# A change to a kernel

A Trainium2 kernel in Tile. Each change is traced through the code before it is run; then its result is given, and at the end why.

## The inputs

From the reference program:

~~~python
D_MODEL = 2048
BATCH = 1
SEQ = 512
DEPTH = 1
D_MIX = D_MODEL
GLA_HEADS = 4
GLA_DK = 64
GLA_DV = 128
GLA_GATE_RANK = 16
GLA_GATE_NORMALIZER = 16.0
HGRN_HEADS = 4
HGRN_DK = 128
HGRN_DV = 128
MLA_HEADS = 8
MLA_Q_RANK = 512
MLA_KV_RANK = 512
MLA_NOPE = 128
MLA_ROPE = 64
MLA_DV = 128
ROPE_THETA = 10000.0
D_FF = -(-8 * D_MODEL // (3 * 256)) * 256
CHUNK = 64
Q_BLOCK = 128
EPS = 1e-6
IN_SIZES = (
    GLA_HEADS * GLA_DK,
    GLA_HEADS * GLA_DK,
    GLA_HEADS * GLA_DV,
    GLA_GATE_RANK,
    GLA_HEADS * GLA_DV,
    HGRN_HEADS * HGRN_DK,
    HGRN_HEADS * HGRN_DK,
    HGRN_HEADS * HGRN_DV,
    HGRN_HEADS * HGRN_DV,
    MLA_Q_RANK,
    MLA_KV_RANK,
    MLA_ROPE,
)
D_IN = sum(IN_SIZES)
kernel_name = "hybrid_gla_hgrn2_mla_sandwich_trunk"
_first_inputs = setup_inputs
_narrow_inputs = setup_inputs
~~~

The reference program's inputs, by name, type and shape:

~~~text
x: float32 [1, 512, 2048]
positions: int32 [1, 512]
attn_pre_norm: float32 [1, 2048]
w_in: float32 [1, 2048, 4688]
gla_gate_w2: float32 [1, 16, 256]
gla_gate_b: float32 [1, 256]
gla_out_norm: float32 [1, 128]
hgrn_lb_logits: float32 [1, 512]
hgrn_out_norm: float32 [1, 128]
mla_q_norm: float32 [1, 512]
mla_wq_b: float32 [1, 512, 1536]
mla_kv_norm: float32 [1, 512]
mla_wkv_b: float32 [1, 512, 2048]
mla_out_norm: float32 [1, 1024]
w_out: float32 [1, 2048, 2048]
attn_post_norm: float32 [1, 2048]
ffn_pre_norm: float32 [1, 2048]
w_gate: float32 [1, 2048, 5632]
w_up: float32 [1, 2048, 5632]
w_down: float32 [1, 5632, 2048]
ffn_post_norm: float32 [1, 2048]
~~~

## The kernel

This version passes the check below. Parts that the changes do not touch are left out, as marked.

~~~python
from contextlib import ExitStack
import numpy as np
import concourse.bass as bass
import concourse.tile as tile
from concourse import mybir
F32 = mybir.dt.float32
F32R = mybir.dt.float32r
I32 = mybir.dt.int32
U8 = mybir.dt.uint8
AF = mybir.ActivationFunctionType
ALU = mybir.AluOpType
PSUM = bass.MemoryType.PSUM
P = 128
S = 512
D = 2048
KT = D // P
DFF = 5632
FT = DFF // P
EPS = 1e-6
NTT = S // P
NU = 62
NMIX = 15
NEXT = 22
NR = 3
NHU = 30
NEA = 8
NPRE = 26
NUNIT = FT
NLAST = 6
NPOOL = 16
NWARM = 8
LEVELS = (64, 32, 16, 8, 4, 2, 1)
O_GQ, O_GK, O_GV, O_GLOW, O_GOUT = 0, 256, 512, 1024, 1040
O_HQ, O_HF, O_HI, O_HOUT = 1552, 2064, 2576, 3088
O_QC, O_KVC, O_KPE = 3600, 4112, 4624
C_PRE, C_POST, C_FFN = 0, 16, 32
C_MQ, C_MKV, C_MO = 48, 52, 56
C_GO, C_HO, C_LB, C_GB = 64, 65, 66, 70
C_INVF, C_SGN = 72, 73
NCC = 74
TWO_PI = 2.0 * np.pi
M23 = float(1.5 * 2 ** 23)
M34 = float(1.5 * 2 ** 34)
def _bits12(v):
    m, e = np.frexp(v)
    return float(np.ldexp(np.floor(m * 4096.0), e - 12))
CW1 = _bits12(TWO_PI)
CW2 = _bits12(TWO_PI - CW1)
CW3 = float(np.float32(TWO_PI - CW1 - CW2))
class Net:
    def __init__(self, tc, t, out):
        self.tc = tc
        self.nc = tc.nc
        self.t = t
        self.out = out
        self.uid = 0
    def nm(self, s):
        self.uid += 1
        return f"{s}{self.uid}"
    def u(self, dt=F32):
        return self.U.tile([P, 512], dt, tag="u", name=self.nm("u"))
    def mx(self, dt=F32):
        return self.M.tile([P, 512], dt, tag="m", name=self.nm("m"))
    def sm(self, n=4, dt=F32):
        return self.C.tile([P, 8], dt, tag="small", name=self.nm("sm"), bufs=20)[:, :n]
    def acc(self):
        return self.PA.tile([P, 512], F32, tag="acc", name=self.nm("acc"))
    def aux(self):
        return self.PX.tile([P, 512], F32, tag="aux", name=self.nm("aux"))
    def hp(self, off=40000):
        return self.tc.high_priority(off)
    def wload(self, src, n=1024):
        st = self.R.tile([P, 1024], F32, tag="ws", name=self.nm("ws"), bufs=NR)[:, :n]
        self.nc.sync.dma_start(st, src)
        return st
    def whi(self, st, n=1024):
        h = self.R.tile([P, 1024], F32R, tag="wh", name=self.nm("wh"), bufs=NR)[:, :n]
        self.nc.scalar.activation(h, st, AF.Copy)
        return h
    def wlo(self, st, h, n=1024, pool=0):
        nc = self.nc
        lo = self.R.tile([P, 1024], F32R, tag="wl", name=self.nm("wl"), bufs=NR)[:, :n]
        d = n - pool
        nc.vector.tensor_tensor(lo[:, :d], st[:, :d], h[:, :d], op=ALU.subtract)
        if pool:
            nc.gpsimd.tensor_tensor(lo[:, d:], st[:, d:], h[:, d:], op=ALU.subtract)
        return lo
    def wsplit(self, src, n=1024):
        with self.hp():
            st = self.wload(src, n)
            h = self.whi(st, n)
            return h, self.wlo(st, h, n)
    def mm3(self, ps, ah, al, bh, bl, start, stop):
        mm = self.nc.tensor.matmul
        mm(ps, lhsT=ah, rhs=bh, start=start, stop=False)
        mm(ps, lhsT=ah, rhs=bl, start=False, stop=False)
        mm(ps, lhsT=al, rhs=bh, start=False, stop=stop)
    def split(self, src, hi=None, lo=None, alloc=None):
        alloc = alloc or self.u
        hi = alloc(F32R) if hi is None else hi
        lo = alloc(F32R) if lo is None else lo
        self.nc.scalar.activation(hi, src, AF.Copy)
        self.nc.vector.tensor_tensor(lo, src, hi, op=ALU.subtract)
        return hi, lo
    def gemm_fm(self, w, blk, xs, evac, ps=None):
        nk = len(xs)
        ps = ps or [self.acc(), self.acc()]
        for kc in range(nk // 4):
            wh, wl = self.wsplit(w[blk, kc])
            for k4 in range(4):
                k = kc * 4 + k4
                xh, xl = xs[k]
                for c in range(2):
                    sl = slice(k4 * 256 + c * P, k4 * 256 + (c + 1) * P)
                    self.mm3(ps[c], wh[:, sl], wl[:, sl], xh, xl, k == 0, k == nk - 1)
        with self.hp():
            for c in range(2):
                evac(c, ps[c])
    def gemm_tm(self, w, blk, xs, evac):
        nk = len(xs)
        ps = [self.acc() for _ in range(NTT)]
        for kc in range(nk // 2):
            wh, wl = self.wsplit(w[blk, kc])
            for k2 in range(2):
                k = kc * 2 + k2
                xh, xl = xs[k]
                ws = slice(k2 * 512, (k2 + 1) * 512)
                for tt in range(NTT):
                    ts = slice(tt * P, (tt + 1) * P)
                    self.mm3(ps[tt], xh[:, ts], xl[:, ts], wh[:, ws], wl[:, ws],
                             k == 0, k == nk - 1)
        with self.hp():
            for tt in range(NTT):
                evac(tt, ps[tt])
    def rstd(self, ss, n, cols, eng=None):
# ... lines 136 to 146 left out
        for _ in range(3):
            eng.tensor_tensor(w, y, y, op=ALU.mult)
            eng.tensor_tensor(w, w, v, op=ALU.mult)
            if eng is nc.vector:
                eng.scalar_tensor_tensor(y, w, 1.5, y, op0=ALU.add, op1=ALU.mult)
            else:
                eng.tensor_scalar(w, w, 1.5, None, op0=ALU.add)
                eng.tensor_tensor(y, y, w, op=ALU.mult)
        return y
    def colsum(self, sqs, ps=None):
        ps = self.aux()[:, :NTT] if ps is None else ps
        for tt in range(NTT):
            for i, sq in enumerate(sqs):
                self.nc.tensor.matmul(ps[:, tt:tt + 1], lhsT=sq[:, tt * P:(tt + 1) * P],
                                      rhs=self.one, start=i == 0, stop=i == len(sqs) - 1)
        return ps
    def bcast(self, r):
        ps = self.aux()
        for tt in range(NTT):
            self.nc.tensor.matmul(ps[:, tt * P:(tt + 1) * P],
                                  lhsT=r[:, tt:tt + 1].broadcast_to([P, P]),
                                  rhs=self.ident, start=True, stop=True)
        return ps
    def colrms(self, sqs, n):
        return self.rstd(self.colsum(sqs), n, NTT)
    def run(self, ctx):
        tc, nc, t = self.tc, self.nc, self.t
        E = ctx.enter_context
        self.C = E(tc.tile_pool(name="cst", bufs=1))
        self.R = E(tc.tile_pool(name="ring", bufs=1))
        self.U = E(tc.tile_pool(name="uni", bufs=NU))
        self.PA = E(tc.tile_pool(name="pacc", bufs=4, space=PSUM))
        self.PX = E(tc.tile_pool(name="paux", bufs=4, space=PSUM))
        nc.scalar.preload_act_table_set("natural_log_exp_and_others")
        self.consts()
        with tc.tile_pool(name="mix", bufs=NMIX) as self.M:
            c = lambda shape, dt, name: self.M.tile(shape, dt, name=name, bufs=1)
# ... lines 184 to 190 left out
        with tc.tile_pool(name="ec", bufs=1, reuse_waits="tile") as self.EC:
            self.wout()
        with tc.tile_pool(name="ext", bufs=NEXT, reuse_waits="tile") as self.M:
            self.down()
    def consts(self):
        nc, t = self.nc, self.t
        c = lambda shape, dt, name: self.C.tile(shape, dt, name=name)
        self.col = c([P, NCC], F32, "col")
        with self.hp():
            nc.sync.dma_start(self.col, t["cols"])
        self.ident = c([P, P], F32, "ident")
        self.one = c([P, 1], F32, "one")
        nc.gpsimd.memset(self.one, 1.0)
        self.lmask = c([P, 7 * 64], U8, "lmask")
    def g(self, i):
        return self.col[:, i:i + 1]
    def load_xk(self, k):
        nc, t = self.nc, self.t
        with self.hp():
            st = self.mx()
            nc.sync.dma_start(st, t["xT"][k])
            xh, xl = self.u(F32R), self.u(F32R)
            nc.scalar.activation(xh, st, AF.Copy, scale=self.g(C_PRE + k))
            nc.vector.scalar_tensor_tensor(xl, st, self.g(C_PRE + k), xh,
                                           op0=ALU.mult, op1=ALU.subtract)
            self.x.append((xh, xl))
        if k == 0:
            self.xss = st
            nc.scalar.activation(st, st, AF.Square)
        else:
            nc.scalar.activation(st, st, AF.Square)
            (nc.vector if k % 2 else nc.gpsimd).tensor_tensor(self.xss, self.xss, st, op=ALU.add)
    def wfirst(self, src):
        nc = self.nc
        r = [self.R.tile([P, 1024], dt, tag=tag, name=self.nm(tag), bufs=NR)
             for dt, tag in ((F32, "ws"), (F32R, "wh"), (F32R, "wl"))]
        for k in range(4):
            st, h, lo = (v[:, k * 256:(k + 1) * 256] for v in r)
            if k == 0:
                self.load_xk(0)
            with self.hp():
                nc.sync.dma_start(st, src[:, k * 256:(k + 1) * 256])
                nc.scalar.activation(h, st, AF.Copy)
                nc.vector.tensor_tensor(lo, st, h, op=ALU.subtract)
            if k:
                self.load_xk(k)
        return r[1], r[2]
    def first_blocks(self, w, evac):
# ... lines 239 to 243 left out
        for i in range(NWARM):
            nc.tensor.matmul(wp, lhsT=wz[:, :P], rhs=wz, start=True, stop=True)
        ps = [[self.acc(), self.acc()] for _ in range(2)]
        for kc in range(KT // 4):
            for b in range(2):
                if kc == 0 and b == 0:
                    wh, wl = self.wfirst(w[b, kc])
                else:
                    wh, wl = self.wsplit(w[b, kc])
                if b == 1 and kc < 3:
                    for k in range(kc * 4 + 4, kc * 4 + 8):
                        self.load_xk(k)
                for k4 in range(4):
                    k = kc * 4 + k4
                    xh, xl = self.x[k]
                    for c in range(2):
                        sl = slice(k4 * 256 + c * P, k4 * 256 + (c + 1) * P)
                        self.mm3(ps[b][c], wh[:, sl], wl[:, sl], xh, xl, k == 0, k == KT - 1)
        nc.sync.dma_start(self.ident, t["ident"])
        self.rx = self.C.tile([P, NTT], F32, name="rx")
# ... lines 264 to 275 left out
    def mixer(self):
        nc, t = self.nc, self.t
        wf, wt = t["wf"], t["wt"]
        def scaled(dst, fn=None, mul=None):
            def ev(c, ps):
                o = self.u()
                dst.append(o)
                if mul is None:
                    nc.vector.tensor_tensor(o, ps, self.rbx, op=ALU.mult)
                else:
                    nc.vector.scalar_tensor_tensor(o, ps, mul, self.rbx,
                                                   op0=ALU.mult, op1=ALU.mult)
                if fn is not None:
                    nc.scalar.activation(o, o, fn)
            return ev
        def tokmaj(dst, fn=AF.Copy):
            def ev(tt, ps):
                o = self.u()
                dst.append(o)
                nc.scalar.activation(o, ps, fn, scale=self.rx[:, tt:tt + 1])
            return ev
        hf, hq, hi, gk, gq, gv, qc, kvc = ([] for _ in range(8))
# ... lines 298 to 304 left out
        def hgrn(h):
            k, b = self.hgrn_prep(h, hf[h])
            yield
            yield from self.gla_group(hq[h], k, b, 1.0, [(hi, h, 0, P, 4 + h)], done)
        def gla(p):
            b = self.gla_prep(p, kpe)
            yield
            yield from self.gla_group(gq[p], gk[p], b, 1.0 / 16.0,
                                      [(gv, 2 * p, 0, 64, 2 * p),
                                       (gv, 2 * p + 1, 64, 128, 2 * p + 1)], done)
        def weave(*gens):
            gens = list(gens)
            while gens:
                for g in list(gens):
                    if next(g, 0) == 0:
                        gens.remove(g)
# ... lines 321 to 346 left out
        qn = [self.split(x) for x in qc]
        def finish():
            for idx, o, r in done:
                sg = gates[2 + idx // 4]
                hs = slice(idx % 4 * P, (idx % 4 + 1) * P)
                for c in range(NTT):
                    cs = slice(c * P, (c + 1) * P)
                    nc.vector.scalar_tensor_tensor(o[:, cs], o[:, cs], r[:, c:c + 1],
                                                   sg[c][:, hs], op0=ALU.mult, op1=ALU.mult)
                y[idx] = o
# ... lines 357 to 363 left out
    def prep_lb(self):
        nc = self.nc
        lg = self.col[:, C_LB:C_LB + 4]
        c = lambda n: self.C.tile([P, 4], F32, name=n)
# ... lines 368 to 379 left out
    def softlog(self, src, bias=0.0):
        nc = self.nc
        l = self.mx()
        nc.scalar.activation(l, src, AF.Abs, bias=bias)
        nc.scalar.activation(l, l, AF.Exp, scale=-1.0)
        nc.scalar.activation(l, l, AF.Ln, bias=1.0)
        return l
    def scan(self, lg):
        b = self.mx()
        self.nc.vector.tensor_tensor_scan(b, self.rmask, lg, 0.0, op0=ALU.mult, op1=ALU.add)
        return b
    def hgrn_prep(self, h, x):
        nc = self.nc
        l = self.softlog(x)
        nc.vector.scalar_tensor_tensor(x, x, 0.0, l, op0=ALU.min, op1=ALU.subtract)
        nc.vector.tensor_scalar(x, x, self.lbc[:, h:h + 1], None, op0=ALU.add)
        l2 = self.softlog(x, self.lbn[:, h:h + 1])
        nc.vector.scalar_tensor_tensor(l, x, self.lba[:, h:h + 1], l2, op0=ALU.max, op1=ALU.add)
        b = self.scan(l)
        nc.scalar.activation(x, l, AF.Exp)
        nc.vector.tensor_scalar(x, x, -1.0, 1.0, op0=ALU.mult, op1=ALU.add)
        return x, b
    def low80(self):
        nc, t = self.nc, self.t
        ps = self.acc()
        for kc in range(2):
            wh, wl = self.wsplit(t["w80"][kc], 640)
            for k8 in range(8):
                k = kc * 8 + k8
                sl = slice(k8 * 80, (k8 + 1) * 80)
                self.mm3(ps[:80, :], wh[:, sl], wl[:, sl], *self.x[k], k == 0, k == KT - 1)
        o = self.u()
        with self.hp():
            nc.vector.tensor_tensor(o[:80], ps[:80], self.rbx[:80], op=ALU.mult)
        return o
    def gla_prep(self, p, low):
        nc = self.nc
        ps = self.aux()
        nc.tensor.matmul(ps, lhsT=self.w2[64:80, p * P:(p + 1) * P], rhs=low[64:80, :],
                         start=True, stop=True)
        z = self.mx()
        nc.scalar.activation(z, ps, AF.Identity, bias=self.g(C_GB + p))
        l = self.softlog(z)
        nc.vector.scalar_tensor_tensor(z, z, 0.0, l, op0=ALU.min, op1=ALU.subtract)
        return self.scan(z)
    def gla_group(self, q, k, b, esc, heads, done):
# ... lines 426 to 428 left out
        A = []
        for (_, _, p0, p1, _) in heads:
# ... lines 431 to 442 left out
        for li, s in enumerate(LEVELS):
# ... lines 444 to 448 left out
            dv = v3(d)
            nc.vector.tensor_tensor(dv[:, :, 1, :], bv[:, :, 1, :], ref, op=ALU.subtract)
            if s > 1:
                nc.vector.tensor_tensor(dv[:, :, 0, :], ref, bv[:, :, 0, :], op=ALU.subtract)
                nc.scalar.activation(d, d, AF.Exp, scale=esc)
                kt = kts[li % 2]
            else:
                nc.scalar.activation(dv[:, :, 1, :], dv[:, :, 1, :], AF.Exp, scale=esc)
                kt = k
            if li < 2:
                nc.gpsimd.tensor_tensor(kt, k, d, op=ALU.mult)
            elif s > 1:
                nc.gpsimd.tensor_tensor(v3(kt)[:, :, 0, :], v3(k)[:, :, 0, :], dv[:, :, 0, :],
                                        op=ALU.mult)
            m = P - s
# ... lines 464 to 478 left out
            else:
                qt = self.M.tile([P, 256], F32, tag="qt", name=self.nm("qt"), bufs=4)
# ... lines 481 to 490 left out
            for hi in range(nh):
                av = A[hi][:m].rearrange("p (c n t s) -> p c n t s", c=NTT, t=2, s=s)[:, :, :, 1, :]
                nc.vector.copy_predicated(av, mk, pv[hi])
            yield
        n3 = 3 * P
        e = self.mx()
# ... lines 497 to 499 left out
        nc.vector.tensor_tensor(d.rearrange("p (c i) -> p c i", c=NTT)[:, :3, :],
                                bv[:, :3, P - 1:P].broadcast_to([P, 3, P]), bv[:, :3, :],
                                op=ALU.subtract)
        nc.scalar.activation(d[:, :n3], d[:, :n3], AF.Exp, scale=esc)
        nc.gpsimd.tensor_tensor(d[:, :n3], d[:, :n3], k[:, :n3], op=ALU.mult)
        yield
        eb = self.sm(4)
        nc.vector.tensor_copy(eb, e.rearrange("p (c i) -> p c i", c=NTT)[:, :, P - 1])
        nc.gpsimd.tensor_tensor(e[:, P:], e[:, P:], q[:, P:], op=ALU.mult)
        ps = self.aux()
        for c in range(3):
            nc.tensor.transpose(ps[:, c * P:(c + 1) * P], d[:, c * P:(c + 1) * P], self.ident)
        kt = self.mx()
        nc.scalar.copy(kt[:, :n3], ps[:, :n3])
        ps = self.aux()
        for c in range(3):
# ... lines 516 to 520 left out
        for c in range(1, 3):
            nc.vector.scalar_tensor_tensor(st[:, c * P:(c + 1) * P], st[:, (c - 1) * P:c * P],
                                           eb[:, c:c + 1], ps[:, c * P:(c + 1) * P],
                                           op0=ALU.mult, op1=ALU.add)
        yield
        res = []
        ss = self.sm(NTT * nh)
        for hi, (v, vh, p0, p1, idx) in enumerate(heads):
# ... lines 529 to 536 left out
            o = (q, k)[hi]
            nc.scalar.copy(o, ps)
            sq = self.mx()
            nc.scalar.activation(sq, o, AF.Square)
# ... lines 541 to 547 left out
    def rope_tables(self):
# ... lines 549 to 551 left out
        V = nc.vector
# ... lines 553 to 555 left out
        V.tensor_scalar(n, r, float(np.float32(1.0 / TWO_PI)), M23, op0=ALU.mult, op1=ALU.add)
        V.tensor_scalar(n, n, M23, None, op0=ALU.subtract)
        V.tensor_scalar(nh, n, M34, None, op0=ALU.add)
        V.tensor_scalar(nh, nh, M34, None, op0=ALU.subtract)
        nl = self.mx()
        V.tensor_tensor(nl, n, nh, op=ALU.subtract)
        for a, cw in ((nh, CW1), (nl, CW1), (nh, CW2), (nl, CW2), (n, CW3)):
            V.scalar_tensor_tensor(r, a, -cw, r, op0=ALU.mult, op1=ALU.add)
        V.tensor_scalar(r, r, 3.1415925, -3.1415925, op0=ALU.min, op1=ALU.max)
        self.cosT, self.sinT = self.u(), self.u()
        nc.scalar.activation(self.sinT, r, AF.Sin, scale=self.g(C_SGN))
        nc.scalar.activation(r, r, AF.Sin, scale=0.5)
        nc.scalar.activation(r, r, AF.Square)
        V.tensor_scalar(self.cosT, r, -2.0, 1.0, op0=ALU.mult, op1=ALU.add)
    def rope(self, x, p1, y):
        nc = self.nc
        xs = self.mx()
        for b in range(0, p1, 64):
            nc.scalar.copy(xs[b:b + 32], x[b + 32:b + 64])
            nc.scalar.copy(xs[b + 32:b + 64], x[b:b + 32])
        nc.gpsimd.tensor_tensor(xs[:p1], xs[:p1], self.sinT[:p1], op=ALU.mult)
        nc.vector.tensor_tensor(y[:p1], x[:p1], self.cosT[:p1], op=ALU.mult)
        nc.vector.tensor_tensor(y[:p1], y[:p1], xs[:p1], op=ALU.add)
    def rope_k(self, low):
        nc = self.nc
        y = self.mx()
        self.rope(low, 64, y)
        nc.scalar.copy(y[64:128], y[0:64])
        self.split(y, self.kph, self.kpl)
    def lat_norm(self, xs, c0):
        nc = self.nc
        sqs = []
        for x in xs:
            sq = self.mx()
            nc.scalar.activation(sq, x, AF.Square)
            sqs.append(sq)
        for i in (0, 2):
            nc.vector.tensor_tensor(sqs[i], sqs[i], sqs[i + 1], op=ALU.add)
        nc.vector.tensor_tensor(sqs[0], sqs[0], sqs[2], op=ALU.add)
        ps = self.bcast(self.colrms(sqs[:1], 512))
        for i, x in enumerate(xs):
            nc.vector.scalar_tensor_tensor(x, x, self.g(c0 + i), ps, op0=ALU.mult, op1=ALU.mult)
    def mla(self, qn, kvn, y):
        nc, t = self.nc, self.t
        mm = nc.tensor.matmul
        scale = (128 + 64) ** -0.5
        ssum = self.u()
        hd = {}
        vs, ropes = {}, {}
        def prep(h):
            if h % 4 == 0:
                vs[h // 4] = v = []
                def ev_v(tt, ps):
                    o = self.u()
                    nc.scalar.copy(o, ps)
                    v.append(o)
                self.gemm_tm(t["wkvv"], h // 4, kvn, ev_v)
            if h % 2 == 0:
                ps = self.acc()
                wh, wl = self.wsplit(t["wqr"][h // 2], 512)
                for k in range(4):
                    sl = slice(k * P, (k + 1) * P)
                    self.mm3(ps, wh[:, sl], wl[:, sl], *qn[k], k == 0, k == 3)
                with self.hp():
                    x = self.mx()
                    nc.scalar.copy(x, ps)
                    yy = self.mx()
                    self.rope(x, P, yy)
                    ropes[h], ropes[h + 1] = ra, rb = self.u(F32R), self.u(F32R)
                    nc.scalar.activation(ra[:64], yy[:64], AF.Copy)
                    nc.scalar.activation(rb[64:], yy[64:], AF.Copy)
                    nc.vector.tensor_tensor(yy[:64], yy[:64], ra[:64], op=ALU.subtract)
                    nc.vector.tensor_tensor(yy[64:], yy[64:], rb[64:], op=ALU.subtract)
                    nc.scalar.activation(ra[64:], yy[:64], AF.Copy)
                    nc.scalar.activation(rb[:64], yy[64:], AF.Copy)
            ps = [self.acc(), self.acc()]
            wh, wl = self.wsplit(t["wqk"][h, 0])
            for k in range(4):
                for c in range(2):
                    sl = slice(k * 256 + c * P, k * 256 + (c + 1) * P)
                    self.mm3(ps[c], wh[:, sl], wl[:, sl], *(qn, kvn)[c][k], k == 0, k == 3)
            with self.hp():
                hd[h] = self.split(ps[0]) + self.split(ps[1])
        def scores(h, tt):
            qh, ql, kh, kl = hd[h]
            rr = ropes[h]
            rs = slice(64 * (h % 2), 64 * (h % 2) + 64)
            ts = slice(tt * P, (tt + 1) * P)
            nk = (tt + 1) * P
            n = max(256, nk)
            ps = self.aux()
            pn = ps[:, :n]
            mm(pn, lhsT=qh[:, ts], rhs=kh[:, :n], start=True, stop=False)
            mm(pn, lhsT=qh[:, ts], rhs=kl[:, :n], start=False, stop=False)
            mm(pn, lhsT=ql[:, ts], rhs=kh[:, :n], start=False, stop=False)
            mm(pn, lhsT=rr[:, ts], rhs=self.kph[:, :n], start=False, stop=False)
            mm(pn, lhsT=rr[rs, ts], rhs=self.kpl[rs, :n], start=False, stop=True)
            s = self.mx()
            m = self.sm(1)
            nc.vector.tensor_tensor_reduce(
                out=s[:, :nk], in0=ps[:, :nk], in1=self.causal[:, 384 - tt * P:512],
                op0=ALU.add, op1=ALU.max, scale=1.0, scalar=-3e38, accum_out=m)
            nb, l = self.sm(1), self.sm(1)
            nc.vector.tensor_scalar(nb, m, -scale, None, op0=ALU.mult)
            nc.scalar.activation(s[:, :nk], s[:, :nk], AF.Exp, bias=nb, scale=scale,
                                 accum_out=l)
            rl1 = self.sm(1)
            nc.vector.reciprocal(rl1, l)
            nc.vector.tensor_scalar(s[:, :nk], s[:, :nk], rl1, None, op0=ALU.mult)
            return s
        def transp(s, nk):
            pt = self.aux()
            for c in range(0, nk, P):
                nc.tensor.transpose(pt[:, c:c + P], s[:, c:c + P], self.ident)
            pT = self.mx()
            nc.scalar.copy(pT[:, :nk], pt[:, :nk])
            return pT
        po = None
        def pv(h, tt, pT):
            nonlocal po
            ts = slice(tt * P, (tt + 1) * P)
            if tt == 0:
                po = self.aux()
            v = vs[h // 4]
            for kt in range(tt + 1):
                mm(po[:, ts], lhsT=v[kt][:, (h % 4) * P:(h % 4 + 1) * P],
                   rhs=pT[:, kt * P:(kt + 1) * P], start=kt == 0, stop=kt == tt)
            if tt < NTT - 1:
                return
            gain = self.g(C_MO + h)
            hi, lo = self.u(F32R), self.u(F32R)
            nc.scalar.activation(hi, po, AF.Copy, scale=gain)
            nc.vector.scalar_tensor_tensor(lo, po, gain, hi, op0=ALU.mult, op1=ALU.subtract)
            y[8 + h] = (hi, lo)
            if h == 0:
                nc.scalar.activation(ssum, po, AF.Square)
            else:
                sq = self.mx()
                nc.scalar.activation(sq, po, AF.Square)
                nc.gpsimd.tensor_tensor(ssum, ssum, sq, op=ALU.add)
        prep(0)
        self.finish()
        prep(1)
        su, pu = {}, {}
        NUN = 8 * NTT
        for i in range(NUN + 3):
            if i < NUN:
                su[i] = scores(i // NTT, i % NTT)
            if i % NTT == 1 and i // NTT + 2 < 8:
                prep(i // NTT + 2)
            if i == 26:
                self.wout_pre(y)
            j = i - 2
            if 0 <= j < NUN:
                pu[j] = transp(su.pop(j), (j % NTT + 1) * P)
            j = i - 3
            if j >= 0:
                pv(j // NTT, j % NTT, pu.pop(j))
        self.ssum = ssum
    def wout_chunk(self, y, b, kc, ps, ts=slice(0, S)):
        wh, wl = self.wsplit(self.t["wo"][b, kc])
        for k4 in range(4):
            k = kc * 4 + k4
            yh, yl = y[k]
            for c in range(2):
                sl = slice(k4 * 256 + c * P, k4 * 256 + (c + 1) * P)
                self.mm3(ps[c][:, ts], wh[:, sl], wl[:, sl], yh[:, ts], yl[:, ts],
                         k % 8 == 0, k % 8 == 7)
    def wout_pre(self, y):
        nc = self.nc
        for i in range(8):
            ps = self.aux()
            for c in range(NTT):
                cs = slice(c * P, (c + 1) * P)
                nc.tensor.transpose(ps[:, cs], y[i][:, cs], self.ident)
            gain = self.g(C_GO if i < 4 else C_HO)
            hi, lo = self.u(F32R), self.u(F32R)
            nc.scalar.activation(hi, ps, AF.Copy, scale=gain)
            nc.vector.scalar_tensor_tensor(lo, ps, gain, hi, op0=ALU.mult, op1=ALU.subtract)
            y[i] = (hi, lo)
        self.wps = {}
        for b in range(2):
            self.wps[b] = [self.acc(), self.acc()]
            for kc in range(2):
                self.wout_chunk(y, b, kc, self.wps[b])
    def wout(self):
        tc, nc = self.tc, self.nc
        p2 = self.wps2
        self.ms = []
        with ExitStack() as ea:
            self.M = ea.enter_context(tc.tile_pool(name="ea", bufs=NEA, reuse_waits="tile"))
            with self.hp():
                for b in range(2):
                    for c in range(2):
                        m, q = self.u(), self.mx()
                        nc.scalar.copy(m, self.wps[b][c])
                        nc.vector.tensor_copy(q, p2[b][c])
                        self.ms.append(m)
                        p2[b][c] = q
            with tc.manual_schedule(engines={mybir.EngineType.PE, mybir.EngineType.DVE,
                                             mybir.EngineType.Activation, mybir.EngineType.Pool}):
                self.bridge(p2, ea)
    def ev(self):
        return self.EC.tile([P, 256], F32, tag="ev", name=self.nm("ev"), bufs=5)
    def gv(self):
        return self.EC.tile([P, 512], F32, tag="g", name=self.nm("g"), bufs=4)
    def bridge(self, q01, ea):
        tc, nc, t, y = self.tc, self.nc, self.t, self.y
        H = (slice(0, 256), slice(256, 512))
        tt_ = nc.vector.tensor_tensor
        x2d, hd, pcd = t["x2d"], t["hd"], t["pcd"]
        ss = self.C.tile([P, 16], F32, name="ss2")
        mss = self.mx()
        ps, rs, sqs = {}, {}, {}
        pre_, post, cur = {}, {}, [0]
        hq = lambda: self.M.tile([P, 256], F32, tag="hq", name=self.nm("hq"), bufs=12)
        rm = [self.EC.tile([P, 256], F32, name=f"rm{i}") for i in range(2)]
        r2 = [self.EC.tile([P, 256], F32, name=f"r2{i}") for i in range(2)]
        def at(d, i, f, *args):
            d.setdefault(i, []).append((f, args))
        def ocolsum():
            rs["o"] = self.colsum([self.ssum])
        def orstd():
            rs["o"] = self.rstd(rs["o"], 1024, NTT)
        def obcast():
            rs["o"] = self.bcast(rs["o"])
        def ocopy():
            self.rbm = self.u()
            nc.scalar.copy(self.rbm, rs["o"])
        def ofix(k):
            m, q = self.ms[k], q01[k // 2][k % 2]
            nc.gpsimd.tensor_tensor(q, q, self.rbm, op=ALU.mult)
            nc.gpsimd.tensor_tensor(m, m, q, op=ALU.add)
            sq = mss if k == 0 else q
            nc.scalar.activation(sq, m, AF.Square)
            if k:
                nc.gpsimd.tensor_tensor(mss, mss, sq, op=ALU.add)
        def wout_mm(b, kc, hf):
            def f(wh, wl):
                if kc % 2 == 0:
                    al = self.aux if kc else self.acc
                    ps[b, hf, kc // 2] = al()[:, :256], al()[:, :256]
                p = ps[b, hf, kc // 2]
                for k4 in range(4):
                    k = kc * 4 + k4
                    yh, yl = y[k]
                    for c in range(2):
                        sl = slice(k4 * 256 + c * P, k4 * 256 + (c + 1) * P)
                        self.mm3(p[c], wh[:, sl], wl[:, sl], yh[:, H[hf]], yl[:, H[hf]],
                                 k % 8 == 0, k % 8 == 7)
            return f
        def evac(b, hf):
# ... lines 808 to 815 left out
            for c in range(2):
                sq = hq()
                nc.scalar.activation(sq, self.ms[2 * b + c][:, H[hf]], AF.Square)
                if b < 7:
                    nc.gpsimd.tensor_tensor(mss[:, H[hf]], mss[:, H[hf]], sq, op=ALU.add)
                sqs[b, hf].append(sq)
        def colsum(hf):
            p = self.aux()
            for i in range(2):
                tt = 2 * hf + i
                ws = [mss[:, tt * P:(tt + 1) * P]]
                ws += [q[:, i * P:(i + 1) * P] for q in sqs[7, hf]]
                for j, wq in enumerate(ws):
                    nc.tensor.matmul(p[:, i:i + 1], lhsT=wq, rhs=self.one,
                                     start=j == 0, stop=j == len(ws) - 1)
            rs[hf] = p[:, :2]
        def rstd(hf):
            rs[hf] = self.rstd(rs[hf], D, 2)
        def bcast(hf):
            p = self.aux()
            for i in range(2):
                nc.tensor.matmul(p[:, i * P:(i + 1) * P],
                                 lhsT=rs[hf][:, i:i + 1].broadcast_to([P, P]),
                                 rhs=self.ident, start=True, stop=True)
            rs[hf] = p[:, :256]
        def rcopy(dst, hf):
            nc.scalar.copy(dst[hf], rs[hf])
        xr = {}
        def xload(hf, k):
            xr[k] = hq()
            nc.sync.dma_start(xr[k], t["xT"][k][:, H[hf]])
        def xk(hf, k):
            m, x = self.ms[k][:, H[hf]], xr.pop(k)
            nc.vector.scalar_tensor_tensor(m, m, self.g(C_POST + k), rm[hf],
                                           op0=ALU.mult, op1=ALU.mult)
            nc.gpsimd.tensor_tensor(m, x, m, op=ALU.add)
        trp = {}
        def tr(kq, tt):
            p = trp[kq, tt] = self.aux()
            for k4 in range(4):
                nc.tensor.transpose(p[:, k4 * P:(k4 + 1) * P],
                                    self.ms[kq * 4 + k4][:, tt * P:(tt + 1) * P], self.ident)
        def trout(kq, tt):
            p = trp.pop((kq, tt))
            o, q = self.mx(), self.mx()
            nc.scalar.copy(o, p)
            nc.sync.dma_start(x2d[tt, kq], o)
            nc.scalar.activation(q, o, AF.Square, accum_out=ss[:, 4 * tt + kq:4 * tt + kq + 1])
        def rstd2(hf):
            r = self.sm(2)
            nc.vector.reduce_sum(r, ss[:, 8 * hf:8 * hf + 8].rearrange("p (t k) -> p t k", t=2),
                                 axis=mybir.AxisListType.X)
            rs[hf] = self.rstd(r, D, 2)
        A = {n: [None] * 8 for n in ("A11", "A12", "A22", "S1", "S2", "S3", "S4")}
        def asplit(n, k, x):
            a = A[n][k] = self.u(F32R)
            nc.scalar.activation(a[:, :256], x, AF.Copy)
            at(pre_, cur[0] + 1, tt_, a[:, 256:], x, a[:, :256], ALU.subtract)
        def uk(hf, k):
            m = self.ms[k][:, H[hf]]
            nc.vector.scalar_tensor_tensor(m, m, self.g(C_FFN + k), r2[hf],
                                           op0=ALU.mult, op1=ALU.mult)
            if hf == 0:
                asplit(("A11", "A12")[k // 8], k % 8, m)
        sv = {}
        def spair(k, part):
            a11, a21 = (self.ms[k][:, h] for h in H)
            a12, a22 = (self.ms[k + 8][:, h] for h in H)
            if part == 0:
                s1, s2, s3 = hq(), hq(), hq()
                tt_(s3, a11, a21, op=ALU.subtract)
                tt_(s1, a21, a22, op=ALU.add)
                asplit("S3", k, s3)
                tt_(s2, s1, a11, op=ALU.subtract)
                asplit("S1", k, s1)
                sv[k] = s2
            else:
                s4, s2 = hq(), sv.pop(k)
                tt_(s4, a12, s2, op=ALU.subtract)
                asplit("S2", k, s2)
                asplit("S4", k, s4)
# ... lines 897 to 900 left out
        def tmp():
            return self.EB.tile([P, 1024], F32, tag="wt", name=self.nm("wt"), bufs=4)
        def tdiff(u, o, a, b):
            d = un[u]
            d[o] = tmp()
            tt_(d[o], d[a], d[b], op=ALU.subtract)
        def early(u, n):
            if n < 3:
                un[u][SRC[n]] = self.wload(wgu[u, n - 1])
            elif n == 6:
                tdiff(u, "t2", "22", "t1")
            elif n == 7:
                tdiff(u, "t3", "22", "12")
            elif n == 3:
                tdiff(u, "t4", "t2", "21")
        def raws(u):
            d = un[u]
            if u < NPRE:
                d["11"] = self.wload(wgu[u, 0])
            for q in (2, 3):
                st = self.EB.tile([P, 1024], F32, tag="wsx", name=self.nm("wsx"), bufs=3)
                nc.sync.dma_start(st, wgu[u, q])
                d["12" if q == 2 else "22"] = st
            if u < NPRE:
                d["21"] = self.wload(wgu[u, 1])
                d["p1"], d["g"] = self.ev(), self.gv()
                nc.sync.dma_start(d["p1"], pcd[u, 0])
                nc.sync.dma_start(d["g"][:, :256], pcd[u, 1])
        SRC = {1: "11", 2: "21", 6: "t2", 7: "t3", 5: "t1", 3: "22", 4: "t4"}
        KIND = {1: "A11", 2: "A12", 3: "S4", 4: "A22", 5: "S1", 6: "S2", 7: "S3"}
        def prod(u, n, pre):
            def f(wh, wl):
                cnt[0] += 1
                p = (self.acc if pre or cnt[0] % 2 else self.aux)()[:, :256]
                for k in range(8):
                    a, c = A[KIND[n]][k], slice(k * P, (k + 1) * P)
                    self.mm3(p, wh[:, c], wl[:, c], a[:, :256], a[:, 256:], k == 0, k == 7)
                un[u][n] = p
            return f
        def pevac(u, n, pre):
            d = un[u]
            p = d.pop(n)
            if n == 1:
                d["p1"] = self.ev()
                nc.scalar.copy(d["p1"], p)
                if pre:
                    nc.sync.dma_start(pcd[u, 0], d["p1"])
            elif n == 2:
                if pre:
                    tt_(d["p1"], p, d["p1"], op=ALU.add)
                    nc.sync.dma_start(pcd[u, 1], d["p1"])
                else:
                    d["g"] = self.gv()
                    tt_(d["g"][:, :256], p, d["p1"], op=ALU.add)
            elif n == 6:
                d["u2"] = self.ev()
                tt_(d["u2"], p, d["p1"], op=ALU.add)
            elif n == 7:
                d["u3"] = self.ev()
                tt_(d["u3"], p, d["u2"], op=ALU.add)
            elif n == 5:
                d["v"] = self.gv()
                tt_(d["v"][:, :256], p, d["u2"], op=ALU.add)
                tt_(d["v"][:, 256:], p, d["u3"], op=ALU.add)
            elif n == 3:
                tt_(d["v"][:, :256], p, d["v"][:, :256], op=ALU.add)
            else:
                tt_(d["g"][:, 256:], d["u3"], p, op=ALU.subtract)
                nc.scalar.activation(d["g"], d["g"], AF.Silu)
        def hout(u):
            d = un[u]
            tt_(d["v"], d["v"], d["g"], op=ALU.mult)
            nc.sync.dma_start(hd[u], d["v"])
            un[u] = None
        items = [(lambda b=b, kc=kc: self.wload(t["wo"][b, kc]), wout_mm(b, kc, hf), 256)
                 for hf in range(2) for b in range(2, 8) for kc in range(4)]
        NB = 24
        at(post, 0, ocolsum)
        at(pre_, 2, orstd)
        at(post, 3, obcast)
        at(pre_, 5, ocopy)
        for k in range(4):
            at(pre_, 5 + 2 * k, ofix, k)
        for hf in range(2):
            o = hf * NB
            for b in range(2, 8):
                at(pre_, o + 4 * (b - 2) + 5, evac, b, hf)
            z = o + NB
            at(post, z + 1, colsum, hf)
            at(pre_, z + 3, rstd, hf)
            at(post, z + 4, bcast, hf)
            at(pre_, z + 6, rcopy, rm, hf)
            for k in range(KT):
                at(pre_, z + 4 + k // 2, xload, hf, k)
                at(pre_, z + 6 + k // 2, xk, hf, k)
            for kq in range(4):
                for tt in range(2):
                    at(post, z + 9 + 2 * kq, tr, kq, 2 * hf + tt)
                    at(pre_, z + 10 + 2 * kq, trout, kq, 2 * hf + tt)
            at(pre_, z + 17, rstd2, hf)
            at(post, z + 18, bcast, hf)
            at(pre_, z + 20, rcopy, r2, hf)
            if hf == 0:
                for k in range(KT):
                    at(pre_, z + 20 + k // 2, uk, hf, k)
            else:
                for k in range(8):
                    at(pre_, z + 20 + 3 * k, uk, hf, k)
                    at(pre_, z + 20 + 3 * k, uk, hf, k + 8)
                    at(pre_, z + 21 + 3 * k, spair, k, 0)
                    at(pre_, z + 22 + 3 * k, spair, k, 1)
        for u0 in range(0, NPRE, 4):
            for n in (1, 2):
                for u in range(u0, min(u0 + 4, NPRE)):
                    i = len(items)
                    items.append((lambda u=u, n=n: self.wload(wgu[u, n - 1]), prod(u, n, True), 256))
                    at(pre_, i + 1, pevac, u, n, True)
        npre = len(items)
        tops = {}
        for u in (*range(NPRE, NUNIT), *range(NPRE)):
            for n in ((6, 7, 5, 3, 4) if u < NPRE else (1, 2, 6, 7, 5, 3, 4)):
                i = len(items)
                if n == 6:
                    at(tops, i - 2, raws, u)
                    at(tops, i - 1, tdiff, u, "t1", "12", "11")
                at(tops, i, early, u, n)
                items.append((lambda u=u, n=n: un[u][SRC[n]], prod(u, n, False), 0))
                at(pre_, i + 1, pevac, u, n, False)
            at(pre_, i + 2, hout, u)
        srcs, his, los = [], [], []
        nt = 0
        for i in range(len(items) + 2):
            cur[0] = i
            n = min(i + 3, len(items))
            while len(srcs) < n:
                srcs.append(items[len(srcs)][0]())
            while len(his) < n:
                his.append(self.whi(srcs[len(his)]))
            for f, args in sorted(pre_.get(i, ()), key=lambda v: v[0] is not rcopy):
                f(*args)
            if i + 5 == npre:
                nt = npre - 2
                ea.close()
                self.EB = ea.enter_context(tc.tile_pool(name="eb", bufs=1, reuse_waits="tile"))
            while nt and nt <= i + 3:
                for f, args in tops.get(nt, ()):
                    f(*args)
                nt += 1
            while len(los) < n:
                j = len(los)
                los.append(self.wlo(srcs[j], his[j], 1024, items[j][2] if j > NPOOL else 0))
            if i < len(items):
                items[i][1](his[i], los[i])
                his[i] = los[i] = srcs[i] = None
            for f, args in post.get(i, ()):
                f(*args)
    def down(self):
        nc, t = self.nc, self.t
        hs = []
        def load(k):
            h = self.u() if k < NHU else self.mx()
            nc.sync.dma_start(h, t["hd"][k])
            hs.append(h)
        for k in range(4):
            load(k)
        gr, x2 = [], {}
        def loads():
            for i in range(4):
                gr.append(self.u())
                nc.scalar.dma_start(gr[i], t["grow"][:, i * 512:(i + 1) * 512].broadcast_to([P, 512]))
            for tt in range(NTT):
                for c in range(4):
                    x2[tt, c] = self.u()
                    nc.scalar.dma_start(x2[tt, c], t["x2d"][tt, c])
        fg, ssc = {}, {}
        def evac(p, tt, ps):
            if p == 0:
                ssc[tt] = self.C.tile([P, 4], F32, name=f"ssc{tt}")
            for c in range(2):
                cc = p * 2 + c
                f = self.u()
                nc.scalar.activation(f, ps[c], AF.Square, accum_out=ssc[tt][:, cc:cc + 1])
                nc.vector.tensor_tensor(f, ps[c], gr[cc], op=ALU.mult)
                fg[tt, cc] = f
        for p in range(2):
            ps = {tt: (self.acc(), self.aux()) for tt in range(NTT)}
            nlast = NLAST if p else 0
            for k in range(FT - nlast):
                wh, wl = self.wsplit(t["wd"][p, k])
                if p == 0 and k + 4 < FT:
                    load(k + 4)
                with self.hp():
                    hh, hl = self.split(hs[k], alloc=self.mx if p or k > 16 else self.u)
                if p == 0 and k == 24:
                    loads()
                for tt in range(NTT):
                    ts = slice(tt * P, (tt + 1) * P)
                    for c in range(2):
                        cs = slice(c * 512, (c + 1) * 512)
                        self.mm3(ps[tt][c], hh[:, ts], hl[:, ts], wh[:, cs], wl[:, cs],
                                 k == 0, k == FT - 1)
            if not p:
# ... lines 1103 to 1106 left out
            for k in range(FT - nlast, FT):
                with self.hp():
                    st = self.wload(t["wd"][p, k])
                    last.append((self.split(hs[k], alloc=self.mx), [self.split(st[:, :512]),
                                                     self.split(st[:, 512:])]))
            for tt in range(NTT):
                ts = slice(tt * P, (tt + 1) * P)
                for i, ((hh, hl), w) in enumerate(last):
                    for c in range(2):
                        self.mm3(ps[tt][c], hh[:, ts], hl[:, ts], *w[c], False, i == nlast - 1)
                evac(p, tt, ps[tt])
                ss = self.sm(1)
# ... lines 1119 to 1125 left out
def _fm(w, cols=None):
    if cols is not None:
        w = w[:, cols]
    k, n = w.shape
    return np.ascontiguousarray(
        w.reshape(k // 512, 4, P, n // 256, 256).transpose(3, 0, 2, 1, 4)
    ).reshape(n // 256, k // 512, P, 1024)
def _tm(w, cols):
    w = w[:, cols]
    k, n = w.shape
    return np.ascontiguousarray(
        w.reshape(k // 256, 2, P, n // 512, 512).transpose(3, 0, 2, 1, 4)
    ).reshape(n // 512, k // 256, P, 1024)
def _r(a, n):
    return np.arange(a, a + n)
def _layout(i):
# ... lines 1142 to 1172 left out
    T = lambda n: f[n][0].reshape(-1, P).T
    invf = np.float32(10000.0) ** (-np.arange(0, 64, 2, dtype=np.float32) / np.float32(64.0))
    sgn = np.where(np.arange(P) % 64 < 32, -1.0, 1.0).astype(np.float32)
    a["cols"] = np.ascontiguousarray(np.concatenate([
        T("attn_pre_norm"), T("attn_post_norm"), T("ffn_pre_norm"), T("mla_q_norm"),
        T("mla_kv_norm"), T("mla_out_norm"), T("gla_out_norm"), T("hgrn_out_norm"),
        T("hgrn_lb_logits"), T("gla_gate_b"), np.tile(invf, 4)[:, None], sgn[:, None]], axis=1))
# ... lines 1180 to 1188 left out
def kernel(**inputs):
# ... lines 1190 to 1193 left out
    t = {n: nc.dram_tensor(n + "_in", v.shape, mybir.dt.from_np(v.dtype),
                           kind="ExternalInput").ap() for n, v in arrays.items()}
    for n, shape in (("x2d", (4, 4, P, 512)), ("hd", (FT, P, 512)), ("pcd", (NPRE, 2, P, 256))):
        t[n] = nc.dram_tensor(n, shape, F32, kind="Internal").ap()
    out = nc.dram_tensor("out_y", (S, D), F32, kind="ExternalOutput").ap()
    with tile.TileContext(nc, schedule_with_timeline_sim=True) as tc, ExitStack() as ctx:
        Net(tc, t, out).run(ctx)
    r = run_bass_kernel_spmd(nc, [{n + "_in": v for n, v in arrays.items()}], core_ids=[0])
    return r.results[0]["out_y"].reshape(1, S, D)
~~~

## The check

Each version is built for the chip and then run in the instruction-level simulator with its race detector on. The run must end, and the outputs must be finite and agree with the reference within bounds. A version can fail by a data race, a semaphore race, a deadlock, NaN or inf, wrong values, a read of memory that it has not written, or a refusal by the build. The simulator fills memory that was never written with NaN and refuses most reads of bytes that still belong to an earlier tile. Tile gives a tile its slot at its first write; tiles of one tag take their slots in the order in which the code first writes them, while other ready work may be reordered; a deadlock over slots is found when the kernel is built.

## Change 1, to the kernel above

~~~diff
--- before.py
+++ after.py
@@ -24,7 +24,7 @@
 NR = 3
 NHU = 30
 NEA = 8
-NPRE = 26
+NPRE = 24
 NUNIT = FT
 NLAST = 6
 NPOOL = 16
@@ -611,31 +611,38 @@
                     v.append(o)
                 self.gemm_tm(t["wkvv"], h // 4, kvn, ev_v)
             if h % 2 == 0:
-                ps = self.acc()
+                pr = self.acc()
                 wh, wl = self.wsplit(t["wqr"][h // 2], 512)
                 for k in range(4):
                     sl = slice(k * P, (k + 1) * P)
-                    self.mm3(ps, wh[:, sl], wl[:, sl], *qn[k], k == 0, k == 3)
-                with self.hp():
-                    x = self.mx()
-                    nc.scalar.copy(x, ps)
-                    yy = self.mx()
-                    self.rope(x, P, yy)
-                    ropes[h], ropes[h + 1] = ra, rb = self.u(F32R), self.u(F32R)
-                    nc.scalar.activation(ra[:64], yy[:64], AF.Copy)
-                    nc.scalar.activation(rb[64:], yy[64:], AF.Copy)
-                    nc.vector.tensor_tensor(yy[:64], yy[:64], ra[:64], op=ALU.subtract)
-                    nc.vector.tensor_tensor(yy[64:], yy[64:], rb[64:], op=ALU.subtract)
-                    nc.scalar.activation(ra[64:], yy[:64], AF.Copy)
-                    nc.scalar.activation(rb[:64], yy[64:], AF.Copy)
+                    self.mm3(pr, wh[:, sl], wl[:, sl], *qn[k], k == 0, k == 3)
             ps = [self.acc(), self.acc()]
             wh, wl = self.wsplit(t["wqk"][h, 0])
             for k in range(4):
                 for c in range(2):
                     sl = slice(k * 256 + c * P, k * 256 + (c + 1) * P)
                     self.mm3(ps[c], wh[:, sl], wl[:, sl], *(qn, kvn)[c][k], k == 0, k == 3)
-            with self.hp():
-                hd[h] = self.split(ps[0]) + self.split(ps[1])
+            yield
+            hd[h] = self.split(ps[0]) + self.split(ps[1])
+            if h % 2:
+                return
+            yy = self.mx()
+            xs = self.mx()
+            for b in range(0, P, 64):
+                nc.scalar.copy(xs[b:b + 32], pr[b + 32:b + 64])
+                nc.scalar.copy(xs[b + 32:b + 64], pr[b:b + 32])
+            nc.vector.tensor_tensor(yy, pr, self.cosT, op=ALU.mult)
+            nc.gpsimd.tensor_tensor(xs, xs, self.sinT, op=ALU.mult)
+            yield
+            nc.vector.tensor_tensor(yy, yy, xs, op=ALU.add)
+            ropes[h], ropes[h + 1] = ra, rb = self.u(F32R), self.u(F32R)
+            nc.scalar.activation(ra[:64], yy[:64], AF.Copy)
+            nc.scalar.activation(rb[64:], yy[64:], AF.Copy)
+            nc.vector.tensor_tensor(yy[:64], yy[:64], ra[:64], op=ALU.subtract)
+            nc.vector.tensor_tensor(yy[64:], yy[64:], rb[64:], op=ALU.subtract)
+            yield
+            nc.scalar.activation(ra[64:], yy[:64], AF.Copy)
+            nc.scalar.activation(rb[:64], yy[64:], AF.Copy)
         def scores(h, tt):
             qh, ql, kh, kl = hd[h]
             rr = ropes[h]
@@ -693,16 +700,22 @@
                 sq = self.mx()
                 nc.scalar.activation(sq, po, AF.Square)
                 nc.gpsimd.tensor_tensor(ssum, ssum, sq, op=ALU.add)
-        prep(0)
+        for _ in prep(0):
+            pass
         self.finish()
-        prep(1)
+        for _ in prep(1):
+            pass
+        stage = iter(())
         su, pu = {}, {}
         NUN = 8 * NTT
         for i in range(NUN + 3):
             if i < NUN:
                 su[i] = scores(i // NTT, i % NTT)
             if i % NTT == 1 and i // NTT + 2 < 8:
-                prep(i // NTT + 2)
+                stage = prep(i // NTT + 2)
+                next(stage)
+            else:
+                next(stage, 0)
             if i == 26:
                 self.wout_pre(y)
             j = i - 2
@@ -998,11 +1011,11 @@
                     at(post, z + 9 + 2 * kq, tr, kq, 2 * hf + tt)
                     at(pre_, z + 10 + 2 * kq, trout, kq, 2 * hf + tt)
             at(pre_, z + 17, rstd2, hf)
-            at(post, z + 18, bcast, hf)
-            at(pre_, z + 20, rcopy, r2, hf)
+            at(post, z + 17 + hf, bcast, hf)
+            at(pre_, z + 19 + hf, rcopy, r2, hf)
             if hf == 0:
                 for k in range(KT):
-                    at(pre_, z + 20 + k // 2, uk, hf, k)
+                    at(pre_, z + 19 + k // 2, uk, hf, k)
             else:
                 for k in range(8):
                     at(pre_, z + 20 + 3 * k, uk, hf, k)
~~~

### Trace

1. The diff in order.
 - `NPRE` goes from 26 to 24. It sets the `pcd` shape, the items list, `raws`, and `if i + 5 == npre`, which closes pool `ea` and opens `eb`.
 - `prep` becomes a generator. The rope product moves to PSUM tile `pr` (tag `acc`). The `hd` splits and rope work lose `hp` and are spread over yields. Tags touched: `acc`, `m`, `u`, `ws`/`wh`/`wl`.
 - The driver drains `prep(0)` and `prep(1)`, then advances `stage` once per `i`.
 - In `bridge`, for hf 0, the second `bcast` and `rcopy r2` move one item earlier (tag `aux`), as does `uk` (tag `u`).

2. Does every generator finish before its results are read? At i=1, `stage = prep(2); next(stage)` issues the matmuls. i=2 writes `hd[2]`, `xs` and the cosine product. i=3 writes `ra`, `rb` and the subtractions. i=4 writes `ra[64:]` and `rb[:64]` and ends. i=5 replaces `stage` with `prep(3)`. `scores` first reads `hd[2]` and `ropes[2]` at i=8. Middle trip: `prep(4)` starts at 9 and ends at 12, for a read at 16. Last: `prep(6)` runs 17 to 20 and `prep(7)` runs 21 to 22, for reads at 24 and 28. An exhausted generator gives 0 through `next(stage, 0)`. No head lacks its halves.

3. Are the four `acc` slots enough while a generator is suspended? An even head holds `pr` and two `ps`, so three. `prep(4)` takes four first in `gemm_tm`, but `evac` reads them within that call. Between yields, `scores`, `transp` and `pv` use `aux` only. `wout_pre` at i=26 takes four, and the last `ps` were read at i=22. While an even head's generator is suspended, `acc` has one spare slot.

4. Are the new operands legal? `nc.scalar.copy(xs[b:b + 32], pr[b + 32:b + 64])` reads PSUM on ScalarE at starts 32, 0, 96, 64. `nc.vector.tensor_tensor(yy, pr, self.cosT, op=ALU.mult)` has one PSUM input, which the Trainium skill's PSUM page allows. GpSimd reads `xs` and `sinT`, both SBUF. ScalarE and VectorE reads of the bank of `pr` would collide if simultaneous, but Tile serializes same-bank accesses of two engines within a tensor. Arithmetic: b=0 and b=64 fill all 128 rows of `xs`, so `yy = pr*cos + xs*sin`, as `rope` computed from its copy.

5. Slots of `m` and `u`: the old code held `x`, `yy`, `xs`; now two tiles survive across yields. The score pipeline adds three `s`, about two `pT` and a `sq`, below 15. The `u` tiles are the same four plus two, allocated later than before, and released by the same score reads. `yy` is taken before `xs` but first written after it, which slot assignment at first write accommodates. Without `hp` only the priority changes; the dependences remain.

6. Schedule of hf 0 in `bridge`, z=24. The last `trout` is at pre 40, so `ss` is complete. `rstd2` is at pre 41, `bcast` at post 41, `rcopy r2` at pre 43, and `uk` from 43 to 50. The sort puts `rcopy` first within 43. Item 48 reads A11: k=7 is scaled at 46 and its low half written at 47. Item 52 reads A12: k=15 is scaled at 50, low half at 51. Both are ready.

7. Could `aux` block there under manual order? Item 38 takes two, evacuated at pre 41; post 39 takes two, read at pre 40. Post 41 takes one, item 42 two, `rcopy` frees one at 43, `evac` frees two at 45, and item 46 takes two. At most three are live. For `u`, 16 `ms`, 32 `y` and `rbm` make 49 of 62; pre 43 and 44 add four, and from item 44 `y` tiles fall free. Neither tag gives a cycle.

8. `NPRE`: groups start at 0, 4, ..., 20, giving 48 items, so `npre` is 48+48=96 instead of 100. Units 24 to 43 compute products 1 and 2 themselves, and units 0 to 23 read `pcd[u]`, whose shape is 24. Every index is written before it is read. `tops` starts at `nt = 94`; unit 24's n=6 is item 98, so `raws` is at 96 and `t1` at 97, the same offsets as before.

9. Does anything still use `ea` at its close? The close moves from i=95 to i=91. hf 1 has z=48, so `spair(7, 1)` is at 48+22+21=91 and runs before the close. It allocates `s4` and calls `asplit("S2", ...)` and `asplit("S4", ...)` with cur 91. These defer `tt_(a[:, 256:], x, a[:, :256])` to pre 92, with `x` an `hq` tile of the closed pool. That read is one trip late; the old close left three trips of margin.

10. Where does this lead? The first `eb` tile is written by `raws(24)` at nt=96, reached at i=93, so the late reads stand earlier in trace order than any writer of `eb`. In manual order VectorE issues them at 92. The release of a tile is generated after tracing and depends on all its accessors, and `eb` has `reuse_waits="tile"`, so the `wsx` DMA would wait for the read of `s2` or `s4` if its tile lies on their bytes. No cycle results, since those reads need only ScalarE's `a[:, :256]`. Values stay intact under that rule; a builder that freezes the accessor list at pool exit would leave the DMA unordered or refuse the access, but no printed line shows that.

11. Weighing: the generator split, the PSUM reads and the hf 0 shift close with counts. The riskiest access is the deferred read of `s2` and `s4` at pre 92 after `ea.close()` at 91. It is closed by its place before `raws` at i=93 together with releases that depend on every accessor. The forecast is a pass, with considerable doubt on that one point.

Verdict before the run: it passes the check (chance of passing: 57 in 100).

### Result

The version passed the check.

## Why change 1 passed

A near version read memory that it had not written, or went out of bounds:

~~~text
RuntimeError: Attempt to read data for sbuf tensor u742_4206 (id: 627) accessed memory that's potentially conflicting with
  - u65_371 (line 61, 
~~~

From that version to this one:

~~~diff
--- before.py
+++ after.py
@@ -627,5 +627,4 @@
             if h % 2:
                 return
-            yield
             yy = self.mx()
             xs = self.mx()
~~~

The easiest break is a generator dropped before its end. `prep` starts when `i % NTT == 1`, so one `stage` gets four advances before the next replaces it. The printed even-head body has three yields, hence four segments: for `prep(2)`, i=1 to 4. The fourth holds `nc.scalar.activation(ra[64:], yy[:64], AF.Copy)` and `nc.scalar.activation(rb[:64], yy[64:], AF.Copy)`. At i=5 `stage = prep(i // NTT + 2)` takes over.

The near version has one more `yield` before `yy = self.mx()`, making five segments. The fifth would be i=5, where the old generator is discarded, so both copies are never issued. `mm(pn, lhsT=rr[:, ts], rhs=self.kph[:, :n], start=False, stop=False)` reads all 128 partitions of `rr`, first for head 2 at i=8. The unwritten half still carries an older tile's bytes, which fits a read of `u742` conflicting with `u65`; that `u742` is a `ra` or `rb` is likely, since the message does not name the instruction. Heads 0 and 1 are safe in both, because `for _ in prep(0)` drains the generator. The deciding rule, four advances for four segments, comes from the code; the refusal of another tile's bytes comes from the check.

On a chip. No chip run of this version is shown, and a pass in the simulator leaves that open.

The trace in hindsight. The forecast was right. Step 2 decided it: it ran `prep(2)` from 1 to 4 with replacement at 5, though it did not remark that no advance is spare.

Step 7 is false in "At most three are live". Item 38 takes two `aux` tiles, held to pre 41, and post 39 takes two more, held to pre 40: four are live, which just fills `bufs=4`. The shift adds nothing there, so its conclusion stands.

Step 11 named the deferred read of `s2` and `s4` after `ea.close()` as riskiest. The pass settles that doubt for the simulator. Step 10 rested on a rule about releases that no line of the printed code shows, and part of `evac` is left out.

To carry over. When straight code becomes a generator advanced by a loop and then replaced, count its segments against the advances it gets, and check that the last segment's writes are not dropped before their reader.
